# A change to a kernel

A Trainium2 kernel in Tile. Each change is traced through the code before it is run; then its result is given, and at the end why.

## The inputs

From the reference program:

~~~python
D_MODEL = 1024
BATCH = 1
SEQ = 512
DEPTH = 2
GRID_W = 64
CTX_LEN = 256
HEAD_DIM = 64
N_HEADS = D_MODEL // HEAD_DIM
HEADS_A = N_HEADS // 2
HEADS_B = N_HEADS - HEADS_A
GQA_GROUP = 4
KV_A = HEADS_A // GQA_GROUP
KV_B = HEADS_B // GQA_GROUP
WINDOW = 128
Q_BLOCK = 128
HEADS_C = D_MODEL // (2 * HEAD_DIM)
FFN_HIDDEN = ((8 * D_MODEL // 3 + 255) // 256) * 256
ROPE_THETA = 10000.0
EPS = 1e-6
NEG_INF = -1e30
N_EVEN = (DEPTH + 1) // 2
N_ODD = DEPTH // 2
EVEN_IN = (HEADS_A + 2 * KV_A + HEADS_B + 2 * KV_B) * HEAD_DIM
EVEN_OUT = (HEADS_A + HEADS_B) * HEAD_DIM
ODD_IN = 3 * 2 * HEADS_C * HEAD_DIM
ODD_OUT = HEADS_C * 2 * HEAD_DIM
kernel_name = "hybrid_dit_window_axial_diff_prefix"
_drawn_inputs = setup_inputs
def setup_inputs(seed: int = 0) -> dict:
    key = jax.random.key(seed)
    ks = jax.random.split(key, 26)
    f32 = jnp.float32
    def nrm(k, shape, s):
        return jax.random.normal(k, shape, f32) * s
    def gain(k, shape):
        return 1.0 + 0.02 * jax.random.normal(k, shape, f32)
    D, F, d = D_MODEL, FFN_HIDDEN, HEAD_DIM
    return {
        "x": nrm(ks[0], (BATCH, SEQ, D), 1.0),
        "c": nrm(ks[1], (BATCH, D), 1.0),
        "ctx": nrm(ks[2], (BATCH, CTX_LEN, D), 1.0),
        "c_ctx": nrm(ks[3], (D,), 1.0),
        "mod_w": nrm(ks[4], (DEPTH, D, 6 * D), 0.5 * D ** -0.5),
        "mod_b": nrm(ks[5], (DEPTH, 6 * D), 0.02),
        "norm_mix_w": gain(ks[6], (DEPTH, D)),
        "norm_ffn_w": gain(ks[7], (DEPTH, D)),
        "ev_w_in": nrm(ks[8], (N_EVEN, D, EVEN_IN), D ** -0.5),
        "ev_w_out": nrm(ks[9], (N_EVEN, EVEN_OUT, D), EVEN_OUT ** -0.5),
        "ev_qn_a": gain(ks[10], (N_EVEN, d)),
        "ev_kn_a": gain(ks[11], (N_EVEN, d)),
        "ev_qn_b": gain(ks[12], (N_EVEN, d)),
        "ev_kn_b": gain(ks[13], (N_EVEN, d)),
        "ev_sink_a": nrm(ks[14], (N_EVEN, HEADS_A), 0.5),
        "od_w_in": nrm(ks[15], (N_ODD, D, ODD_IN), D ** -0.5),
        "od_w_out": nrm(ks[16], (N_ODD, ODD_OUT, D), ODD_OUT ** -0.5),
        "od_qn": gain(ks[17], (N_ODD, d)),
        "od_kn": gain(ks[18], (N_ODD, d)),
        "od_lq1": nrm(ks[19], (N_ODD, d), 0.1),
        "od_lk1": nrm(ks[20], (N_ODD, d), 0.1),
        "od_lq2": nrm(ks[21], (N_ODD, d), 0.1),
        "od_lk2": nrm(ks[22], (N_ODD, d), 0.1),
        "od_subln": gain(ks[23], (N_ODD, 2 * d)),
        "ffn_w_in": nrm(ks[24], (DEPTH, D, 2 * F), D ** -0.5),
        "ffn_w_out": nrm(ks[25], (DEPTH, F, D), F ** -0.5),
    }
def setup_inputs(seed=0):
    import zlib
    import numpy as np
    out = dict(_drawn_inputs(seed))
    spreads = {}
    factors = {'norm_mix_w': 8.0,
     'norm_ffn_w': 6.625,
     'ev_qn_a': 8.0,
     'ev_kn_a': 8.0,
     'ev_qn_b': 8.0,
     'ev_kn_b': 8.0,
     'ev_sink_a': 8.0,
     'od_qn': 8.0,
     'od_kn': 8.0,
     'od_lq1': 8.0,
     'od_lk1': 8.0,
     'od_lq2': 37.516,
     'od_lk2': 8.0,
     'od_subln': 197.35}
    for name, (base, spread) in spreads.items():
        noise = np.random.default_rng([zlib.crc32(name.encode()), seed]).standard_normal(out[name].shape)
        drawn = base * np.exp(spread * noise) if base else spread * noise
        out[name] = __import__('jax').numpy.asarray(drawn.astype(out[name].dtype))
    for name, factor in factors.items():
        out[name] = (out[name] * factor).astype(out[name].dtype)
    return out
~~~

## The kernel

This version passes the check below. Parts that the changes do not touch are left out, as marked.

~~~python
import math
from contextlib import ExitStack, contextmanager
import numpy as np
import concourse.bass as bass
import concourse.tile as tile
from concourse import mybir
from concourse._compat import with_exitstack
F32 = mybir.dt.float32
F32R = mybir.dt.float32r
BF16 = mybir.dt.bfloat16
AF = mybir.ActivationFunctionType
ALU = mybir.AluOpType
AX = mybir.AxisListType
AP = bass.AP
P = 128
D = 1024
KT = D // P
SEQ = 512
CTX = 256
NT = (SEQ + CTX) // P
NTX = SEQ // P
TOK = SEQ + CTX
HD = 64
FFN = 2816
NF = FFN // P
EPS = 1e-6
NEG = -1e30
GRID_W = 64
THETA = 10000.0
CTX_FIRST = (4, 5, 0, 1, 2, 3)
WBUF = 5
PBUF = 4
MODS0 = (0, 2, 2, 0)
MODS1 = (2, 2, 2, 2, 2, 3, 3, 4, 4, 0)
LAM_INIT = 0.8 - 0.6 * math.exp(-0.3)
C_ID, C_S2, C_ONE, C_S4 = 0, 128, 130, 258
C_N = C_S4 + 4
def swap_pairs(ap):
    dims = [list(d) for d in ap.ap]
    step, n = dims[-1]
    return AP(ap.tensor, ap.offset + step, dims[:-1] + [[2 * step, n // 2], [-step, 2]])
def bc(ap, pos, n):
    dims = [list(d) for d in ap.ap]
    return AP(ap.tensor, ap.offset, dims[:pos] + [[0, n]] + dims[pos:])
def dram_rows(ap, n=P):
    return AP(ap.tensor, ap.offset, [[0, n]] + [list(d) for d in ap.ap])
@with_exitstack
def backbone(es: ExitStack, tc: tile.TileContext, x, c, ctx, c_ctx, mod_w, mod_b, norm_mix_w, norm_ffn_w,
# ... lines 49 to 52 left out
    PSUM = bass.MemoryType.PSUM
    cp = es.enter_context(tc.tile_pool(name="cp", bufs=1))
    keep = es.enter_context(tc.tile_pool(name="keep", bufs=1))
    small = es.enter_context(tc.tile_pool(name="small", bufs=6))
    dram = es.enter_context(tc.tile_pool(name="dram", bufs=1, space=bass.MemoryType.DRAM))
    p_1 = es.enter_context(tc.tile_pool(name="p_1", bufs=1, space=PSUM))
    pairs = ExitStack()
    p_sc = pairs.enter_context(tc.tile_pool(name="p_sc", bufs=2, space=PSUM, reuse_waits="tile"))
    turn = {"acc": 0, "tr": 0, "sum": 0}
    def phase_pool(name, side="left"):
        return tc.tile_pool(name=name, bufs=1, side=side, reuse_waits="tile")
    class Pool:
        def __init__(self, name, side="left"):
            self.cm = phase_pool(name, side)
            self.pool = self.cm.__enter__()
        def close(self):
            self.cm.__exit__(None, None, None)
    def raw_tile(shape, name):
        return keep.tile(shape, F32, name=name, tag="raw", bufs=2)
    def acc_tile(name, n=512, one=None):
        if one is None:
            one = turn["acc"] = 1 - turn["acc"]
        return p_1.tile([P, 512], F32, name=name, tag=f"acc{one}")[:, :n]
    def tr_tile(name, shape, dt=F32, one=None):
        if one is None:
            one = turn["tr"] = 1 - turn["tr"]
        return p_1.tile(shape, dt, name=name, tag=f"tr{one}")
    @contextmanager
    def behind(*names):
        with ExitStack() as st:
            for name in names:
                if name in turn:
                    st.enter_context(tc.issue_after(turn[name].ins))
            yield
    def f32(ap):
        return ap.bitcast(F32)
    cst = cp.tile([P, C_N], F32, name="cst")
    nc.sync.dma_start(cst, consts)
    start = Pool("start")
    rows = start.pool.tile([48, P], F32, name="rows")
# ... lines 93 to 96 left out
    brows = start.pool.tile([96, P], F32, name="brows")
    nc.scalar.dma_start(brows, mod_b.rearrange("l (k p) -> (l k) p", p=P))
    ident = cst[:, C_ID:C_ID + P]
    identr = cp.tile([P, P], F32R, name="identr")
    nc.scalar.copy(identr, ident)
    identb = cp.tile([P, P], BF16, name="identb")
    nc.scalar.copy(identb, ident)
    maskb = cp.tile([P, 2, P], BF16, name="maskb")
    mk = start.pool.tile([P, 2, P], F32, name="mk")
    nc.scalar.dma_start(mk, masks)
    nc.scalar.copy(maskb, mk)
    neghalf = cp.tile([P, 8], F32, name="neghalf")
# ... lines 109 to 112 left out
    cols = cp.tile([P, 48], F32, name="cols")
# ... lines 114 to 116 left out
    bcol = cp.tile([P, 2, 6, KT], F32, name="bcol")
    nc.vector.tensor_copy(bcol.rearrange("p l j k -> p (l j k)"), pb)
    s_pad = cp.tile([P, KT, 32], F32, name="s_pad")
# ... lines 120 to 122 left out
    def rsqrt(ss, n, inv, tag):
        r = small.tile([P, n], F32, name="rs_" + tag, tag="rs_" + tag)
        nc.gpsimd.tensor_scalar(r, ss, inv, EPS, ALU.mult, ALU.add)
        nc.gpsimd.tensor_tensor(r, r, neghalf[:, :n], ALU.pow)
        return r
    modc = [cp.tile([P, 6, KT, 2], F32, name=f"modc{l}") for l in range(2)]
    aff = [cp.tile([P, 2, KT, 2], F32, name=f"aff{l}") for l in range(2)]
    def mod_chunk(l, part, n, new_tile, pool, bank, wide=None, room=("modr", 1)):
        width, pieces = 256, 2
        c0 = part * D + n * width
        ps = p_1.tile([P, width], F32, name="mod", tag=bank) if wide is None else \
            wide.tile([P, 1024], F32, name="mod", tag="sc")[:, :width]
# ... lines 135 to 144 left out
        r = pool.tile([P, width], F32, name="modr", tag=room[0], bufs=room[1])
# ... lines 146 to 148 left out
        pc2 = p_1.tile([P, nb, 2], F32, name="modcol", tag=bank)
# ... lines 150 to 152 left out
    def mod_chunks_by_pool(chunks, pool):
        width = 256
        all_accs = []
        for l, part, n, streams in chunks:
            c0 = part * D + n * width
            accs = [pool.tile([P, width], F32, name="ma", tag="ma", bufs=4) for _ in range(streams)]
            for pc in range(2):
                w = pool.tile([P, 4, width], F32, name="modw", tag="mw", bufs=2)
                nc.sync.dma_start(
                    w, mod_w[l, pc * 4 * P:(pc + 1) * 4 * P, c0:c0 + width].rearrange("(j p) n -> p j n", p=P))
                for i, acc in reversed(list(enumerate(accs))):
                    pr = pool.tile([P, 4, width], F32, name="modp", tag="mp", bufs=1) if i else w
# ... lines 165 to 189 left out
    def add_mod(l, part, k0, k1, ps, streams):
        mc = modc[l][:, part, k0:k1, 0:streams]
        nc.vector.tensor_tensor(mc, ps, bc(bcol[:, l, part, k0:k1], 2, streams), ALU.add)
        if part in (1, 4):
            f = 0 if part == 1 else 1
            w0 = 16 + 16 * f + 8 * l
            nc.vector.scalar_tensor_tensor(aff[l][:, f, k0:k1, 0:streams], mc, 1.0,
                                           bc(cols[:, w0 + k0:w0 + k1], 2, streams), ALU.add, ALU.mult)
    gmem = {}
    def gate_mem(l, part, i):
        ps = tr_tile("gps", [KT, P])
        nc.tensor.transpose(ps, modc[l][:, part, :, i], ident)
        row = small.tile([KT, P], F32, name="grow", tag="grow", bufs=2)
        nc.vector.tensor_copy(row, ps)
        mem = gmem[l, part, i] = dram.tile([KT, P], F32, name="gmem", tag=f"gmem{l}{part}{i}")
        nc.sync.dma_start(mem, row)
    def gate_row(l, part, i, pool):
        if (l, part, i) not in gmem:
            gate_mem(l, part, i)
        g = pool.tile([P, D], F32, name=f"g{i}", tag=f"g{i}")
        with tc.issue_after(turn["load"].ins):
            nc.sync.dma_start(g, dram_rows(gmem[l, part, i].rearrange("k p -> (k p)")))
        return g
    hT = [[keep.tile([P, KT, SEQ], F32R, name=f"hT{j}", tag=f"hT{j}"), None] for j in range(2)]
    def ctx_room(shape, dtype, name):
        return [keep.tile(shape, dtype, name=f"{name}{j}", tag=f"hTc{j}") for j in range(2)]
    def open_ctx():
        for j, new in enumerate(ctx_room([P, KT, TOK - SEQ], F32R, "hTc")):
            hT[j][1] = new
    open_ctx()
    def cols_T(j, s0, s1):
        return hT[j][0][:, :, s0:s1] if s1 <= SEQ else hT[j][1][:, :, s0 - SEQ:s1 - SEQ]
    def tile_T(j, t):
        return cols_T(j, t * P, (t + 1) * P)
    def norm_steps(t, xt, l, f, pool, tags=(("nh", 2), ("nhc", 2)), room=None):
        i = 0 if t < NTX else 1
        h, hc = room or (pool.tile([P, KT, P], F32, name=name, tag=tag, bufs=n)
                         for name, (tag, n) in zip(("nh", "nhc"), tags))
        ss = small.tile([P, 1], F32, name="nss", tag="nss")
        xt = xt.rearrange("p (k c) -> p k c", c=P)
        turn["square"] = nc.scalar.activation(h, xt, AF.Square, accum_out=ss)
        r = rsqrt(ss, 1, 1.0 / D, "n")
        nc.scalar.activation(h, xt, AF.Copy, scale=r)
        yield
        for g in range(2):
            pt = tr_tile("npt", [P, 4, P])
            for k in range(4):
                turn["npt"] = nc.tensor.transpose(pt[:, k, :], h[:, 4 * g + k, :], ident)
            ks = slice(4 * g, 4 * g + 4)
            for k in range(4):
                kk = 4 * g + k
                sc, sh = aff[l][:, f, kk, i:i + 1], modc[l][:, 3 * f, kk, i:i + 1]
                if g:
                    nc.scalar.activation(hc[:, kk, :], pt[:, k, :], AF.Identity, bias=sh, scale=sc)
                else:
                    nc.vector.tensor_scalar(hc[:, kk, :], pt[:, k, :], sc, sh, ALU.mult, ALU.add)
            hi = tile_T(0, t)[:, ks]
            turn["hi"] = nc.scalar.copy(hi, hc[:, ks])
            lo = (nc.gpsimd if g else nc.vector).tensor_sub(tile_T(1, t)[:, ks], hc[:, ks], f32(hi))
            if not g:
                turn["lo"] = lo
    def norm_hT(*args, **kw):
        with tc.high_priority(300):
            for _ in norm_steps(*args, **kw):
                pass
    def unit(pool, views, shape, bufs, name, sub=None, new_tile=raw_tile):
        raw = new_tile(shape, name + "r")
        for dst, src in views(raw):
            turn["load"] = nc.sync.dma_start(dst, src)
        p_hi, p_lo = pool if isinstance(pool, tuple) else (pool, pool)
        hi = p_hi.tile(shape, F32R, name=name + "h", tag="whi", bufs=bufs)
        lo = p_lo.tile(shape, F32R, name=name + "l", tag="wlo", bufs=bufs)
        nc.scalar.copy(hi, raw)
        (sub or nc.vector).tensor_sub(lo, raw, f32(hi))
        return hi, lo
    def load_x(t, back=False):
        xt = keep.tile([P, D], F32, name=f"x{t}", tag="xo", bufs=6)
        src, t0 = (out if back else x, t) if t < NTX else (ctx, t - NTX)
        nc.sync.dma_start(xt, src[0, t0 * P:(t0 + 1) * P, :])
        return xt
    def rope_tables(pool, wq, wk):
        rp = raw_tile([P, NTX, 2, HD], "rp")
        nc.sync.dma_start(rp, rope)
        w = pool.tile([P, 2, HD], F32, name="rw", tag="rw")
# ... lines 274 to 276 left out
        tb = pool.tile([P, 2, NTX, 2, HD], F32, name="rt", tag="rt")
# ... lines 278 to 284 left out
    def head_tables(pool, wq, wk, nq, nk):
# ... lines 286 to 288 left out
        w = pool.tile([P, 2, 2, HD], F32, name="rw", tag="rw")
# ... lines 290 to 294 left out
        tb = pool.tile([P, NTX, 2, n, HD], F32, name="rt", tag="rt")
        wc = pool.tile([P, n, HD], F32, name="rc", tag="rc")
# ... lines 297 to 302 left out
    def rotate_all(raw, h0, n, t, wc, tb, pool):
        sq = pool.tile([P, n * HD], F32, name="sq", tag="qz", bufs=2)
        nc.scalar.activation(sq, raw, AF.Square)
        ss = small.tile([P, n], F32, name="qss", tag="qss")
        nc.vector.tensor_reduce(ss, sq.rearrange("p (h d) -> p h d", d=HD), AX.X, ALU.add)
        r = rsqrt(ss, n, 1.0 / HD, "q")
        y = pool.tile([P, n, HD], F32, name="qy", tag="qy", bufs=2)
        rh = raw.rearrange("p (h d) -> p h d", d=HD)
# ... lines 311 to 313 left out
        z = pool.tile([P, n, HD], F32, name="qz", tag="qz", bufs=2)
# ... lines 315 to 319 left out
    def rotate(raw, nq, nk, t, w, tb, pool):
        n = nq + nk
        sq = pool.tile([P, n * HD], F32, name="sq", tag="qz", bufs=2)
        nc.scalar.activation(sq, raw, AF.Square)
        ss = small.tile([P, n], F32, name="qss", tag="qss")
        nc.vector.tensor_reduce(ss, sq.rearrange("p (h d) -> p h d", d=HD), AX.X, ALU.add)
        r = rsqrt(ss, n, 1.0 / HD, "q")
        y = pool.tile([P, n, HD], F32, name="qy", tag="qy", bufs=2)
        rh = raw.rearrange("p (h d) -> p h d", d=HD)
# ... lines 329 to 333 left out
        z = pool.tile([P, n, HD], F32, name="qz", tag="qz", bufs=2)
# ... lines 335 to 340 left out
        return y, r
    def project(ps, t, ws, c0, c1, ks=range(KT)):
        hs = [tile_T(j, t) for j in range(2)]
        for k in ks:
            whi, wlo = ws[k // 2]
            a, b = whi[:, k % 2, c0:c1], wlo[:, k % 2, c0:c1]
            nc.tensor.matmul(ps, hs[0][:, k, :], a, start=k == 0, stop=False)
            nc.tensor.matmul(ps, hs[0][:, k, :], b, start=False, stop=False)
            nc.tensor.matmul(ps, hs[1][:, k, :], a, start=False, stop=k == KT - 1)
    def residual(xt, ps, g, n, pool=None, eng=nc.vector, rb=2):
        tmp = ps if pool is None else pool.tile([P, 512], F32, name="rtmp", tag="rtmp", bufs=rb)
        nc.vector.tensor_mul(tmp, ps, g[:, n * 512:(n + 1) * 512])
        eng.tensor_add(xt[:, n * 512:(n + 1) * 512], xt[:, n * 512:(n + 1) * 512], tmp)
    def split(pool, src, shape, tag, bufs):
        hi = pool.tile(shape, F32R, name=tag + "h", tag=tag + "h", bufs=bufs)
        lo = pool.tile(shape, F32R, name=tag + "l", tag=tag + "l", bufs=bufs)
        turn[tag] = nc.scalar.copy(hi, src), nc.vector.tensor_sub(lo, src, f32(hi))
        return hi, lo
    def weights0(b, wp, sub, new_tile=raw_tile):
        qc, kc, vc = ((b * 256, 512 + 64 * b, 640 + 64 * b) if b < 2 else
                      (768 + (b - 2) * 256, 1280 + 64 * (b - 2), 1408 + 64 * (b - 2)))
        ws = []
        for u in range(4):
            def views(raw, u=u):
                for c0, c1, s in ((0, 256, qc), (256, 320, kc), (320, 384, vc)):
                    yield raw[:, :, c0:c1], ev_w_in[0, u * 256:(u + 1) * 256, s:s + c1 - c0].rearrange(
                        "(j p) n -> p j n", p=P)
            ws.append(unit(wp, views, [P, 2, 384], WBUF, "wi", sub, new_tile))
        return ws
    def tables0(j, tabs, wp):
        tabs[j] = rope_tables(wp, *((ev_qn_a[0], ev_kn_a[0]) if j == 0 else (ev_qn_b[0], ev_kn_b[0])))
    def in_proj0(b, ws, tabs, wp, st, qp):
        wc, tb = tabs[b // 2]
        kT = st.tile([P, 2, TOK], F32R, name="kT", tag="kT")
        vv = st.tile([P, NT, HD], F32, name="vv", tag="vv")
# ... lines 376 to 378 left out
        for t in CTX_FIRST:
            ps = acc_tile("inps", 384, one=0) if b else p_sc.tile([P, 1024], F32, name="inps", tag="sc")[:, :384]
# ... lines 381 to 383 left out
            raw = wp.tile([P, 384], F32, name="qkv", tag="qkv", bufs=2)
# ... lines 385 to 388 left out
            qd = wp.tile([P, 4, 2, HD], F32R, name="qd", tag="qd", bufs=2)
            nc.scalar.copy(qd[:, :, 0, :], y[:, 0:4])
            nc.vector.tensor_sub(qd[:, :, 1, :], y[:, 0:4], f32(qd[:, :, 0, :]))
            kd = wp.tile([P, 2, 2, HD], F32R, name="kd", tag="kd", bufs=2)
# ... lines 393 to 397 left out
            def late(t=t, qd=qd, kd=kd):
                pt = tr_tile("qpt", [P, 4, P], F32R)
                for h in range(4):
                    nc.tensor.transpose(pt[:, h, :], qd[:, h].rearrange("p a d -> p (a d)"), identr)
                qt = qp.tile([P, 4, P], F32R, name="qt", tag="qt", bufs=6)
                nc.scalar.copy(qt, f32(pt))
                qs[t] = qt
                pk = tr_tile("kpt", [P, 2, P], F32R)
                for j in range(2):
                    nc.tensor.transpose(pk[:, j, :], kd[:, j].rearrange("p a d -> p (a d)"), identr)
                nc.scalar.copy(kT[:, :, t * P:(t + 1) * P], f32(pk))
# ... lines 409 to 411 left out
    def attend0(b, t, state, o_t, sink, negsink, mp):
# ... lines 413 to 429 left out
        P4 = mp.tile([P, 4, TOK], F32, name="Pt", tag="Pt", bufs=2)
        Pt = [P4[:, h, :] for h in range(4)]
        for hp in range(2):
            nm = small.tile([P, 2], F32, name="nm", tag="nm")
            sm = small.tile([P, 2], F32, name="sm", tag="sm")
            hs = 4 * b + 2 * hp
            for hh in range(2):
                sc = p_sc.tile([P, 1024], F32, name="sc", tag="sc")
# ... lines 438 to 447 left out
                if isA:
                    mx = small.tile([P, 1], F32, name="mx", tag="mx")
# ... lines 450 to 455 left out
            if isA:
                es_ = small.tile([P, 2], F32, name="es", tag="es")
# ... lines 458 to 460 left out
            rc = small.tile([P, 2], F32, name="rc", tag="rc")
# ... lines 462 to 483 left out
    def neg_lambda(mp):
        lqk = mp.tile([HD, 4], F32, name="lqk")
        for j, a in enumerate((od_lq1, od_lk1, od_lq2, od_lk2)):
            nc.sync.dma_start(lqk[:, j:j + 1], a.rearrange("o d -> d o"))
        lpr = mp.tile([HD, 2], F32, name="lpr")
# ... lines 489 to 492 left out
        lex = mp.tile([P, 2], F32, name="lex")
        nc.scalar.activation(lex, lps, AF.Exp)
        nlam = mp.tile([P, 1], F32, name="nlam")
# ... lines 496 to 498 left out
    def in_proj1(h, tabs, wp, st, wh, qp, late):
# ... lines 500 to 502 left out
            def views(raw, u=u):
                for j in range(3):
                    yield raw[:, :, j * P:(j + 1) * P], od_w_in[
                        0, u * 256:(u + 1) * 256, j * D + h * P:j * D + (h + 1) * P].rearrange(
                        "(j p) n -> p j n", p=P)
            ws.append(unit(wh, views, [P, 2, 384], WBUF, "wi", nc.gpsimd if h or u % 2 else nc.vector))
        kT = st.tile([P, 2, TOK], F32R, name="kT", tag="kT")
        vv = st.tile([P, NT, P], F32, name="vv", tag="vv")
# ... lines 511 to 513 left out
        if h == 0:
            for t in (4, 0):
                two = p_sc.tile([P, 2, 512], F32, name="inps", tag="sc")
# ... lines 517 to 523 left out
        for t in CTX_FIRST:
# ... lines 525 to 532 left out
            raw = wp.tile([P, 384], F32, name="qkv", tag="qkv", bufs=4)
# ... lines 534 to 538 left out
            if nq:
                qd = wp.tile([P, 2, 2, 2, HD], F32R, name="qd", tag="qd", bufs=3)
# ... lines 541 to 543 left out
            kd = wp.tile([P, 2, 2, HD], F32R, name="kd", tag="kd", bufs=3)
# ... lines 545 to 548 left out
            def transposes(t=t, nq=nq, qd=qd if nq else None, kd=kd):
                if nq:
# ... lines 551 to 554 left out
                    qt = qp.tile([P, 2, 2, P], F32R, name="qt", tag="qt", bufs=5)
# ... lines 556 to 565 left out
    def attend1(h, t, state, o_t, nlam, subln, mp):
        qs, kT, vv = state
        mx = small.tile([P, 2], F32, name="mx", tag="mx")
        sm = small.tile([P, 2], F32, name="sm", tag="sm")
        E = []
        for a in range(2):
            sc = p_sc.tile([P, 1024], F32, name="sc", tag="sc")
# ... lines 573 to 578 left out
            e = mp.tile([P, TOK], F32, name="e", tag="e", bufs=PBUF)
            nc.scalar.activation(e, s, AF.Exp, bias=mx[:, a:a + 1], accum_out=sm[:, a:a + 1])
            E.append(e)
        rc = small.tile([P, 2], F32, name="rc", tag="rc")
        nc.vector.reciprocal(rc, sm)
        rt = small.tile([P, 1], F32, name="rt", tag="rt")
# ... lines 585 to 589 left out
        for g0, m in ((0, 4), (4, 2)):
# ... lines 591 to 593 left out
            PT = mp.tile([P, 4, P], F32, name="PT", tag="PT", bufs=3)
# ... lines 595 to 602 left out
        nc.scalar.activation(oc, av, AF.Copy, scale=rc[:, 0:1])
        ss = small.tile([P, 1], F32, name="oss", tag="oss")
        o1 = mp.tile([P, P], F32, name="o1", tag="o1", bufs=2)
        nc.scalar.activation(o1, oc, AF.Square, accum_out=ss)
        r = rsqrt(ss, 1, 1.0 / P, "o")
        nc.vector.scalar_tensor_tensor(oc, oc, r, subln, ALU.mult, ALU.mult)
    def out_units(wp, w_out, subs=(nc.gpsimd,), rooms=(raw_tile,)):
        ws = []
        for k in range(KT):
            def views(raw, k=k):
                yield raw, w_out[0, k * P:(k + 1) * P, :]
            ws.append(unit(wp, views, [P, D], 8, "wo", subs[k % len(subs)], rooms[k % len(rooms)]))
        return ws
    class OutProj:
        def __init__(self, l, ws, o_t, xs, pool):
            self.l, self.ws, self.o_t, self.xs, self.g = l, ws, o_t, xs, {}
            for i in range(2 if l == 0 else 1):
                self.g[i] = gate_row(l, 2, i, pool)
        def operand(self, t):
            if self.xs[t] is None:
                self.xs[t] = load_x(t, self.l == 1)
            ohi, olo = tile_T(0, t), tile_T(1, t)
            if self.l == 0:
                nc.scalar.copy(ohi, self.o_t[t])
                nc.gpsimd.tensor_sub(olo, self.o_t[t], f32(ohi))
                return
            for q in range(2):
                pt = tr_tile("opt", [P, 4, P])
                for k in range(4):
                    kk = 4 * q + k
                    nc.tensor.transpose(pt[:, k, :], self.o_t[t][:, kk * P:(kk + 1) * P], ident)
                nc.scalar.copy(ohi[:, 4 * q:4 * q + 4], pt)
                nc.vector.tensor_sub(olo[:, 4 * q:4 * q + 4], pt, f32(ohi[:, 4 * q:4 * q + 4]))
        def sums(self, t, bank=None, pool=None, add=nc.vector):
            ohi, olo = tile_T(0, t), tile_T(1, t)
            for n in range(2):
                ps = acc_tile("ops", one=bank)
                for k in range(KT):
                    a, b = (z[:, n * 512:(n + 1) * 512] for z in self.ws[k])
                    nc.tensor.matmul(ps, ohi[:, k, :], a, start=k == 0, stop=False)
                    nc.tensor.matmul(ps, ohi[:, k, :], b, start=False, stop=False)
                    nc.tensor.matmul(ps, olo[:, k, :], a, start=False, stop=k == KT - 1)
                residual(self.xs[t], ps, self.g[0 if t < NTX else 1], n, pool, add, 1)
    def ffn(l, xs, ntok, wp, fp, done, mods=()):
# ... lines 647 to 650 left out
        wo, hid = [], []
        for p in range(NF // 2):
            def w_in(c0, name):
                res = []
                for u in range(2):
                    def views(raw, u=u):
                        yield raw, ffn_w_in[l, u * 512:(u + 1) * 512, c0:c0 + 256].rearrange(
                            "(j p) n -> p j n", p=P)
                    with behind(*(("square",) if p == 0 and name == "wu" and u else
                                  ("silu", "hh", "hl")[:1 if name == "wg" else 3] if p == 1 and ntok == NTX else ())):
                        res.append(unit(wp, views, [P, 4, 256], 8, name))
                return res
            wg, wu = w_in(p * 256, "wg"), w_in(FFN + p * 256, "wu")
            for j in range(2):
                def views(raw, j=j):
                    yield raw, ffn_w_out[l, (2 * p + j) * P:(2 * p + j + 1) * P, :]
                with behind(*(("hi", "lo") if p == 0 else ())):
                    wo.append(unit(wp, views, [P, D], 8, "wd"))
            for j in range(2):
                def half(w, ps, sgs, hold=KT):
                    for sg in sgs:
                        for k in range(KT):
                            whi, wlo = (z[:, k % 4, j * P:(j + 1) * P] for z in w[k // 4])
                            with behind(*(("npt",) if k >= hold else ())):
                                for a, b, q in ((whi, 0, 0), (whi, 1, 1), (wlo, 0, 2)):
                                    for s0, s1 in sg:
                                        nc.tensor.matmul(ps[:, s0:s1], a, cols_T(b, s0, s1)[:, k, :],
                                                         start=k == 0 and q == 0, stop=k == KT - 1 and q == 2)
                if p == 0 and ntok == NTX:
                    if j == 0:
                        both = [p_sc.tile([P, 2, 512], F32, name=name, tag="sc") for name in ("pg", "pu")]
# ... lines 682 to 687 left out
                elif p == 0 and j == 0:
                    pg, pu = (p_sc.tile([P, 1024], F32, name=name, tag="sc") for name in ("pg", "pu"))
# ... lines 690 to 692 left out
                else:
                    pg, pu = (p_sc.tile([P, 1024], F32, name=name, tag="sc") for name in ("pg", "pu"))
# ... lines 695 to 697 left out
                sg = fp.tile([P, n_tok], F32, name="sg", tag="sg", bufs=1)
# ... lines 699 to 705 left out
            for i, mod in enumerate(mods[0] if p == 0 and mods else ()):
                mod_chunk(*mod, lambda shape, name: fp.tile(shape, F32, name=name, tag="mw", bufs=2), fp, f"tr{i % 2}", room=("ma", 4))
# ... lines 708 to 717 left out
            for t in CTX_FIRST[:ntok] if ntok > NTX else range(ntok):
                for n in range(2):
                    if nj > 2:
                        ps = acc_tile("dps")
                    else:
                        turn["sum"] = (turn["sum"] + 1) % 4
                        ps = p_1.tile([P, 512], F32, name="dps", tag=("acc0", "tr0", "acc1", "tr1")[turn["sum"]])
                    for j in range(nj):
# ... lines 726 to 729 left out
                        nc.tensor.matmul(ps, hl, a, start=False, stop=j == nj - 1)
                    residual(xs[t], ps, g[0 if t < NTX else 1], n)
                    if p == NF // 2 - 1:
                        done(t, n)
            wo, hid = [], []
    PRODUCTS = {"P1": ("G1", "B11", 0), "P2": ("G2", "B21", 2), "P3": ("S4", "B22", 1), "P4": ("U2", "T4", 0),
                "P5": ("S1", "T1", 1), "P6": ("S2", "T2", 0), "P7": ("S3", "T3", 0)}
    QUARTERS = ("G1", "U1", "G2", "U2")
    def gate_up_blocks(l, N, H, order, raws, ring, ahead, tmp, hid, singles):
        raw, sums, ops, psum, tmps = {}, {}, {}, {}, {}
        def uses(f, p):
            return p[:2] if p in plain else PRODUCTS[p][0]
        plain = [w + th for w in QUARTERS for th in "12"]
        steps = [s for s in order if not callable(s)]
        last = {(f, uses(f, p)): i for i, (f, p) in enumerate(steps)}
        need = list(dict.fromkeys((f, uses(f, p)) for f, p in steps))
        loaded = 0
        def load(f):
            nonlocal loaded
            while loaded <= min(f, NF - 1):
                for name in QUARTERS:
                    c0 = loaded * P + (FFN if name[0] == "U" else 0)
                    u = int(name[1]) - 1
                    w = raw[loaded, name] = raws.tile([P, 4, P], F32, name="wr", tag="wr", bufs=8)
                    turn["load"] = nc.sync.dma_start(
                        w, ffn_w_in[l, u * 512:(u + 1) * 512, c0:c0 + P].rearrange("(j p) n -> p j n", p=P))
                loaded += 1
        def source(n):
            if n >= len(need):
                return
            f, name = need[n]
            load(f)
            if name[0] != "S":
                return
            if name == "S3":
                w = raw[f, "U1"]
                nc.gpsimd.tensor_sub(w, raw[f, "G1"], w)
            else:
                w = tr_tile("ws", [P, 4, P])
                a, b, op = {"S1": ((f, "U1"), (f, "U2"), ALU.add), "S2": ((f, "S1"), (f, "G1"), ALU.subtract),
                            "S4": ((f, "G2"), (f, "S2"), ALU.subtract)}[name]
                nc.vector.tensor_tensor(w, raw[a], raw[b], op)
            raw[f, name] = w
        def operand(n):
            source(n + 1)
            if n < len(need):
                w = raw[need[n]]
                hi = ring.tile([P, 4, P], F32R, name="wbh", tag="wbh", bufs=ahead)
                lo = ring.tile([P, 4, P], F32R, name="wbl", tag="wbl", bufs=ahead)
                nc.scalar.copy(hi, w)
                ops[need[n]] = hi, lo
            if n:
                f, name = need[n - 1]
                hi, lo = ops[need[n - 1]]
                (nc.gpsimd if name == "G2" else nc.vector).tensor_sub(lo, raw[need[n - 1]], f32(hi))
                if name == "U2":
                    load(f + 2)
        def bank(f, i):
            if (f, i) not in psum:
                if i == 2:
                    psum[f, 2] = acc_tile("pz")
                else:
                    psum[f, i] = singles.tile([P, 512], F32, name=f"p{i}", tag=f"p{i}")
            return psum[f, i]
        def product(f, p):
            whi, wlo = ops[f, uses(f, p)]
            if p in plain:
                b, i = f"B{p[1:]}", int(p[0] == "U")
                th = int(p[2]) - 1
                ps = bank(f, i)[:, th * N:(th + 1) * N]
                first, final = p[1] == "1", p[1] == "2"
            else:
                _, b, i = PRODUCTS[p]
                ps = bank(f, i)[:, :N]
                first, final = p in ("P1", "P2", "P5"), p in ("P2", "P3", "P4")
            for k in range(4):
                for q, (w, h) in enumerate(((whi, 0), (whi, 1), (wlo, 0))):
                    nc.tensor.matmul(ps, w[:, k, :], H[b][h][:, k, :], start=first and k == 0 and q == 0,
                                     stop=final and k == 3 and q == 2, skip_group_check=True)
            def copied(tag):
                c = tmps[f, tag] = tmp.tile([P, N], F32, name=tag, tag=tag, bufs=2)
                nc.scalar.copy(c, ps)
            def gates():
                if (f, "cg") not in tmps:
                    tmps[f, "cg"] = tmp.tile([P, 2 * N], F32, name="cg", tag="cg", bufs=2)
                return tmps[f, "cg"]
            if p == "P1":
                copied("s1")
            elif p == "P5":
                copied("s5")
            elif p == "P6":
                copied("s2")
            elif p in ("P2", "P3"):
                a, s = (0, "s1") if p == "P2" else (1, "s2")
                nc.vector.tensor_add(gates()[:, a * N:(a + 1) * N], ps, tmps[f, s])
                if p == "P3":
                    nc.scalar.activation(gates(), gates(), AF.Silu)
            elif p == "P7":
                nc.vector.tensor_add(bank(f, 0)[:, N:2 * N], ps, tmps[f, "s5"])
            elif p == "G22":
                nc.scalar.activation(gates(), bank(f, 0)[:, :2 * N], AF.Silu)
            elif p == "U22":
                nc.vector.tensor_mul(hid(f), gates(), bank(f, 1)[:, :2 * N])
            elif p == "P4":
                nc.vector.tensor_mul(hid(f), gates(), bank(f, 0)[:, :2 * N])
        source(0)
        n = i = 0
        while n <= len(need) and n < ahead:
            operand(n)
            n += 1
        for s in order:
# ... lines 841 to 844 left out
            while n <= len(need) and (n - ahead >= len(need) or last[need[n - ahead]] <= i):
# ... lines 846 to 848 left out
    def way_out1(xs, hidr, pool, singles):
        banks = [p_1.tile([P, 512], F32, name="dps", tag=tag) for tag in ("tr0", "tr1", "acc0", "acc1")]
        banks += [singles.tile([P, 512], F32, name="dps", tag=tag) for tag in ("p0", "p0", "p1", "p1")]
        places = [(t, n) for t in range(NTX) for n in range(2)]
        held = 4
        ready = {}
        def ready_hid(f):
            def views(raw):
                yield raw, ffn_w_out[1, f * P:(f + 1) * P, :]
            w = unit(pool, views, [P, D], 5, "wd")
            hi = pool.tile([P, SEQ], F32R, name="hdh", tag="hdh", bufs=5)
            lo = pool.tile([P, SEQ], F32R, name="hdl", tag="hdl", bufs=5)
            nc.scalar.copy(hi, hidr[f])
            nc.vector.tensor_sub(lo, hidr[f], f32(hi))
            ready[f] = (hi, lo), w
        def sums(f, i):
            (t, n), ps = places[i], banks[i]
            hh, hl = (z[:, t * P:(t + 1) * P] for z in ready[f][0])
            a, b = (z[:, n * 512:(n + 1) * 512] for z in ready[f][1])
            nc.tensor.matmul(ps, hh, a, start=f == 0, stop=False)
            nc.tensor.matmul(ps, hh, b, start=False, stop=False)
            nc.tensor.matmul(ps, hl, a, start=False, stop=f == NF - 1)
        g = gate_row(1, 5, 0, pool)
        for f in range(NF - held):
            ready_hid(f)
            for i in range(len(places)):
                sums(f, i)
        for f in range(NF - held, NF):
            ready_hid(f)
        for i, (t, n) in enumerate(places):
            for f in range(NF - held, NF):
                sums(f, i)
            residual(xs[t], banks[i], g, n)
            nc.sync.dma_start(out[0, t * P:(t + 1) * P, n * 512:(n + 1) * 512], xs[t][:, n * 512:(n + 1) * 512])
    class Pairs:
        def __init__(self):
            self.new = self.last = None
        def push(self, gen):
            self.flush()
            self.new, self.last = gen, self.new
            next(gen)
            if self.last:
                next(self.last)
        def step(self):
            next(self.new)
            self.flush()
        def flush(self):
            for _ in self.last or ():
                pass
            self.last = None
        def end(self):
            self.flush()
            for _ in self.new:
                pass
    class Staggered:
        def __init__(self):
            self.last = ()
        def push(self, gen):
            next(gen)
            self.flush()
            self.last = gen
        def flush(self):
            for _ in self.last:
                pass
            self.last = ()
    def start_tile(shape, name):
        return start.pool.tile(shape, F32, name=name, tag="mw", bufs=6)
    def start_mod(n):
        for part in range(2):
            mod_chunk(0, part, n, raw_tile if n == 3 and part == 0 else start_tile, start.pool, f"acc{part}", p_sc)
    wp = Pool("mw0", "right")
    xs = {t: load_x(t) for t in CTX_FIRST[:2]}
# ... lines 921 to 923 left out
    xT = start.pool.tile([P, KT, TOK], F32, name="xT")
    for t in CTX_FIRST:
        h = start.pool.tile([P, D], F32, name="nh", tag="nh", bufs=2)
        ss = small.tile([P, 1], F32, name="nss", tag="nss")
        nc.scalar.activation(h, xs[t], AF.Square, accum_out=ss)
        nc.vector.tensor_scalar(h, xs[t], rsqrt(ss, 1, 1.0 / D, "n"), None, ALU.mult)
        for g in range(2):
            pt = tr_tile("npt", [P, 4, P])
# ... lines 932 to 940 left out
        for s0, s1, ks in ((SEQ, TOK, slice(k - 1, k + 1)), (0, SEQ, slice(k, k + 1))):
# ... lines 942 to 950 left out
    at = Pool("mix0")
    sink = at.pool.tile([P, 8], F32, name="sink")
    nc.sync.dma_start(sink, dram_rows(ev_sink_a[0]))
    negsink = at.pool.tile([P, 8], F32, name="negsink")
# ... lines 955 to 961 left out
    o_t = [keep.tile([P, KT, P], F32, name=f"o{t}", tag="xo", bufs=6) for t in range(NT)]
    att = Pairs()
    for b in range(4):
        order = CTX_FIRST if b < 3 else tuple(range(NT))
# ... lines 966 to 1027 left out
    def done0(t, n):
        if n == 0:
            return
        if t < NTX:
            nc.sync.dma_start(out[0, t * P:(t + 1) * P, :], xs[t])
        norm_hT(t, xs[t], 1, 0, fp.pool, (("mw", 2), ("mp", 1)))
# ... lines 1034 to 1047 left out
    at = Pool("mix1")
    subln = at.pool.tile([P, P], F32, name="subln")
# ... lines 1050 to 1055 left out
    def stream():
        for h in range(8):
            proj = in_proj1(h, tabs, wp.pool, states[(7 - h) % 3].pool, wh, at.pool, late)
            state[h] = next(proj)
            yield from proj
    tiles = stream()
    emitted = 0
    def emit(n):
        nonlocal emitted
        while emitted < min(n, 8 * NT):
            next(tiles)
            emitted += 1
    emit(NT)
    o_t = [keep.tile([P, D], F32, name=f"o{t}", tag="xo", bufs=6) for t in range(NTX)]
    xs = [None] * NTX
    for h in range(8):
        for t in range(NTX):
            att.push(attend1(h, t, state[h], o_t, nlam, subln, at.pool))
            if h == 7 and t == 0:
# ... lines 1075 to 1082 left out
                ws = out_units(wp.pool, od_w_out, (nc.gpsimd, nc.vector), (raw_tile, raw_tile, lambda shape, name:
                               opa.pool.tile(shape, F32, name=name, tag="wor", bufs=1)))
# ... lines 1085 to 1091 left out
    for t in range(3, NTX):
        oproj.operand(t)
        oproj.sums(t)
    opa.close()
    states[0].close()
    at.close()
    wp.close()
    pairs.close()
    singles = es.enter_context(tc.tile_pool(name="singles", bufs=2, space=PSUM))
    ring = Pool("ring1")
    hop = Pool("hop1")
    hida = Pool("hida", "right")
    half = SEQ // 2
    tmp = Pool("tmp1")
    rawh = Pool("rawh1")
    rh = rawh.pool.tile([P, KT, SEQ], F32, name="rawh")
    norms = []
    for t in range(NTX):
        h = rawh.pool.tile([P, KT, P], F32, name="nh", tag="nh", bufs=2)
        norms.append(norm_steps(t, xs[t], 1, 1, None, room=(h, rh[:, :, t * P:(t + 1) * P])))
        with tc.high_priority(300):
            for _ in norms[t] if t < 3 else range(1):
                if t == 3:
                    next(norms[t])
    tc2 = ctx_room([P, KT, TOK - SEQ], F32R, "hTt")
    t1 = [hop.pool.tile([P, 4, half], F32R, name=f"t1{j}") for j in range(2)]
    cut = lambda z, kh, th: z[:, 4 * kh:4 * kh + 4, half * th:half * (th + 1)]
    whole = [hT[j][0] for j in range(2)]
    H = {f"B{kh + 1}{th + 1}": [cut(z, kh, th) for z in whole] for kh in range(2) for th in range(2)}
    H |= {"T1": t1, "T2": [z[:, 0:4, :] for z in tc2], "T3": [z[:, 4:8, :] for z in tc2], "T4": H["B12"]}
    b11, b12, b21, b22 = cut(rh, 0, 0), cut(rh, 0, 1), cut(rh, 1, 0), cut(rh, 1, 1)
    def differences():
        with tc.high_priority(300):
            for _ in norms[3]:
                pass
            for name, dst, a, b, eng in (("T1", b11, b12, b11, nc.vector), ("T2", b11, b22, b11, nc.vector),
                                         ("T3", b12, b22, b12, nc.gpsimd), ("T4", b21, b21, b11, nc.vector)):
                eng.tensor_sub(dst, a, b)
                if name != "T4":
                    split_into(H[name], dst)
    def split_into(to, src):
        hi, lo = to
        nc.scalar.copy(hi, src)
        nc.vector.tensor_sub(lo, src, f32(hi))
    def last_difference():
        with tc.high_priority(300):
            split_into(H["T4"], b21)
        rawh.close()
        hidb.append(Pool("hidb", "right"))
    hidb = []
    hidr = {}
    def hid_room(f):
        hidr[f] = (hida if f < 12 else hidb[0]).pool.tile([P, SEQ], F32, name=f"hid{f}")
        return hidr[f]
    order = [(0, w + "1") for w in QUARTERS] + [differences, (1, "P1"), (1, "P2")]
    order += [(0, w + "2") for w in QUARTERS] + [last_difference] + [(1, p) for p in ("P5", "P6", "P3", "P7")]
    for f in range(2, NF):
        order += [(f, "P1"), (f, "P5"), (f - 1, "P4")] + [(f, p) for p in ("P6", "P2", "P3", "P7")]
    order.append((NF - 1, "P4"))
    with tc.manual_schedule(engines={mybir.EngineType.PE}):
        gate_up_blocks(1, half, H, order, ring.pool, ring.pool, 9, tmp.pool, hid_room, singles)
        tmp.close()
        hop.close()
        ring.close()
        g2 = Pool("g2")
        way_out1(xs, hidr, g2.pool, singles)
    g2.close()
    hidb[0].close()
    hida.close()
def _constants():
    k = np.zeros((P, C_N), np.float32)
    p = np.arange(P)
    k[:, C_ID:C_ID + P] = np.eye(P)
    k[:, C_S2] = p % 32 == 0
    k[:, C_S2 + 1] = p % 32 == 1
    k[:, C_ONE:C_ONE + P] = 1.0
    k[:, C_S4:] = p[:, None] == 32 * np.arange(4)
    t = np.arange(SEQ)
    nf = HD // 4
    inv = np.float32(THETA) ** (-np.arange(nf, dtype=np.float32) / np.float32(nf))
    ang = np.concatenate([(t // GRID_W).astype(np.float32)[:, None] * inv,
                          (t % GRID_W).astype(np.float32)[:, None] * inv], axis=-1).astype(np.float32)
    cos, sin = np.cos(ang), np.sin(ang)
    r = np.empty((SEQ, 2, HD), np.float32)
    r[:, 0] = np.repeat(cos, 2, axis=-1)
    r[:, 1, 0::2] = -sin
    r[:, 1, 1::2] = sin
    r = np.ascontiguousarray(r.reshape(NTX, P, 2, HD).transpose(1, 0, 2, 3))
    m = np.empty((P, 2, P), np.float32)
    m[:, 0] = np.where(p[None, :] >= p[:, None], 0.0, NEG)
    m[:, 1] = np.where(p[None, :] <= p[:, None], 0.0, NEG)
    return {"consts": k, "masks": m, "rope": r}
_INS = ["x", "c", "ctx", "c_ctx", "mod_w", "mod_b", "norm_mix_w", "norm_ffn_w",
# ... lines 1185 to 1187 left out
_OUTS = [((1, SEQ, D), "float32")]
def kernel(**inputs):
# ... lines 1190 to 1196 left out
    for name in _INS:
        a = np.ascontiguousarray(inputs[name])
        arrays[f"in_{name}_dram"] = a
        args.append(nc.dram_tensor(f"in_{name}_dram", a.shape, _mybir.dt.from_np(a.dtype), kind="ExternalInput").ap())
    for i, (shape, dtype) in enumerate(_OUTS):
        dt = _mybir.dt.from_np(np.dtype(dtype))
        args.append(nc.dram_tensor(f"out_{i}_dram", shape, dt, kind="ExternalOutput").ap())
# ... lines 1204 to 1209 left out
~~~

## The check

Each version is built for the chip and then run in the instruction-level simulator with its race detector on. The run must end, and the outputs must be finite and agree with the reference within bounds. A version can fail by a data race, a semaphore race, a deadlock, NaN or inf, wrong values, a read of memory that it has not written, or a refusal by the build. The simulator fills memory that was never written with NaN and refuses most reads of bytes that still belong to an earlier tile. Tile gives a tile its slot at its first write; tiles of one tag take their slots in the order in which the code first writes them, while other ready work may be reordered; a deadlock over slots is found when the kernel is built. The race detector takes semaphore waits and drains, with what follows from them, as order. Queue order serves between TensorE's matmuls and transposes, except in the row-tile case below; on another engine it does not order a compute instruction's write after an earlier compute instruction's read, whatever the distance. It also counts as data races, when nothing orders them, two engines on one PSUM bank and 32-partition quadrant, reads included; two matmuls from different row tiles of one tiling mode into one bank and quadrant; and two Pool instructions in which different Q7 cores both read or both write the same 16 partitions, the cores being counted from each operand's start partition. A wait on an engine's compute instruction covers its earlier compute instructions. Most reads of SBUF or PSUM bytes last written under another tensor's name are refused, padding included.

## Change 1, to the kernel above

~~~diff
--- before.py
+++ after.py
@@ -225,6 +225,7 @@
         i = 0 if t < NTX else 1
         h, hc = room or (pool.tile([P, KT, P], F32, name=name, tag=tag, bufs=n)
                          for name, (tag, n) in zip(("nh", "nhc"), tags))
+        halves = hc if isinstance(hc, list) else [hc[:, 0:4], hc[:, 4:8]]
         ss = small.tile([P, 1], F32, name="nss", tag="nss")
         xt = xt.rearrange("p (k c) -> p k c", c=P)
         turn["square"] = nc.scalar.activation(h, xt, AF.Square, accum_out=ss)
@@ -240,12 +241,12 @@
                 kk = 4 * g + k
                 sc, sh = aff[l][:, f, kk, i:i + 1], modc[l][:, 3 * f, kk, i:i + 1]
                 if g:
-                    nc.scalar.activation(hc[:, kk, :], pt[:, k, :], AF.Identity, bias=sh, scale=sc)
+                    nc.scalar.activation(halves[g][:, k], pt[:, k, :], AF.Identity, bias=sh, scale=sc)
                 else:
-                    nc.vector.tensor_scalar(hc[:, kk, :], pt[:, k, :], sc, sh, ALU.mult, ALU.add)
+                    nc.vector.tensor_scalar(halves[g][:, k], pt[:, k, :], sc, sh, ALU.mult, ALU.add)
             hi = tile_T(0, t)[:, ks]
-            turn["hi"] = nc.scalar.copy(hi, hc[:, ks])
-            lo = (nc.gpsimd if g else nc.vector).tensor_sub(tile_T(1, t)[:, ks], hc[:, ks], f32(hi))
+            turn["hi"] = nc.scalar.copy(hi, halves[g])
+            lo = (nc.gpsimd if g else nc.vector).tensor_sub(tile_T(1, t)[:, ks], halves[g], f32(hi))
             if not g:
                 turn["lo"] = lo
     def norm_hT(*args, **kw):
@@ -735,7 +736,7 @@
     PRODUCTS = {"P1": ("G1", "B11", 0), "P2": ("G2", "B21", 2), "P3": ("S4", "B22", 1), "P4": ("U2", "T4", 0),
                 "P5": ("S1", "T1", 1), "P6": ("S2", "T2", 0), "P7": ("S3", "T3", 0)}
     QUARTERS = ("G1", "U1", "G2", "U2")
-    def gate_up_blocks(l, N, H, order, raws, ring, ahead, tmp, hid, singles):
+    def gate_up_blocks(l, N, H, order, next_raw, ring, ahead, tmp, hid, singles, early, first_raw):
         raw, sums, ops, psum, tmps = {}, {}, {}, {}, {}
         def uses(f, p):
             return p[:2] if p in plain else PRODUCTS[p][0]
@@ -750,7 +751,7 @@
                 for name in QUARTERS:
                     c0 = loaded * P + (FFN if name[0] == "U" else 0)
                     u = int(name[1]) - 1
-                    w = raw[loaded, name] = raws.tile([P, 4, P], F32, name="wr", tag="wr", bufs=8)
+                    w = raw[loaded, name] = (first_raw if loaded == 0 else next_raw)(name)
                     turn["load"] = nc.sync.dma_start(
                         w, ffn_w_in[l, u * 512:(u + 1) * 512, c0:c0 + P].rearrange("(j p) n -> p j n", p=P))
                 loaded += 1
@@ -774,8 +775,8 @@
             source(n + 1)
             if n < len(need):
                 w = raw[need[n]]
-                hi = ring.tile([P, 4, P], F32R, name="wbh", tag="wbh", bufs=ahead)
-                lo = ring.tile([P, 4, P], F32R, name="wbl", tag="wbl", bufs=ahead)
+                hi, lo = early[n] if n < len(early) else (
+                    ring.tile([P, 4, P], F32R, name=name, tag=name, bufs=ahead) for name in ("wbh", "wbl"))
                 nc.scalar.copy(hi, w)
                 ops[need[n]] = hi, lo
             if n:
@@ -834,7 +835,7 @@
                 nc.vector.tensor_mul(hid(f), gates(), bank(f, 0)[:, :2 * N])
         source(0)
         n = i = 0
-        while n <= len(need) and n < ahead:
+        while n <= len(need) and n < len(early) + ahead:
             operand(n)
             n += 1
         for s in order:
@@ -842,7 +843,7 @@
                 s()
                 continue
             product(*s)
-            while n <= len(need) and (n - ahead >= len(need) or last[need[n - ahead]] <= i):
+            while n <= len(need) and (n == len(need) or last[need[n - ahead]] <= i):
                 operand(n)
                 n += 1
             i += 1
@@ -1098,17 +1099,18 @@
     wp.close()
     pairs.close()
     singles = es.enter_context(tc.tile_pool(name="singles", bufs=2, space=PSUM))
+    hids = Pool("hids")
+    def slot(name, shape=(P, 4, SEQ), dtype=F32):
+        return hids.pool.tile(list(shape), dtype, name=name, tag="hid", bufs=6)
     ring = Pool("ring1")
     hop = Pool("hop1")
-    hida = Pool("hida", "right")
     half = SEQ // 2
     tmp = Pool("tmp1")
-    rawh = Pool("rawh1")
-    rh = rawh.pool.tile([P, KT, SEQ], F32, name="rawh")
+    rh = [slot(f"rawh{kh}") for kh in range(2)]
+    nh = slot("nh", (P, 2, KT, P))
     norms = []
     for t in range(NTX):
-        h = rawh.pool.tile([P, KT, P], F32, name="nh", tag="nh", bufs=2)
-        norms.append(norm_steps(t, xs[t], 1, 1, None, room=(h, rh[:, :, t * P:(t + 1) * P])))
+        norms.append(norm_steps(t, xs[t], 1, 1, None, room=(nh[:, t % 2], [z[:, :, t * P:(t + 1) * P] for z in rh])))
         with tc.high_priority(300):
             for _ in norms[t] if t < 3 else range(1):
                 if t == 3:
@@ -1119,7 +1121,7 @@
     whole = [hT[j][0] for j in range(2)]
     H = {f"B{kh + 1}{th + 1}": [cut(z, kh, th) for z in whole] for kh in range(2) for th in range(2)}
     H |= {"T1": t1, "T2": [z[:, 0:4, :] for z in tc2], "T3": [z[:, 4:8, :] for z in tc2], "T4": H["B12"]}
-    b11, b12, b21, b22 = cut(rh, 0, 0), cut(rh, 0, 1), cut(rh, 1, 0), cut(rh, 1, 1)
+    b11, b12, b21, b22 = (z[:, :, half * th:half * (th + 1)] for z in rh for th in range(2))
     def differences():
         with tc.high_priority(300):
             for _ in norms[3]:
@@ -1136,28 +1138,36 @@
     def last_difference():
         with tc.high_priority(300):
             split_into(H["T4"], b21)
-        rawh.close()
-        hidb.append(Pool("hidb", "right"))
-    hidb = []
+    first = [slot(f"first{j}", (P, 4, 4, P), F32R) for j in range(2)]
     hidr = {}
     def hid_room(f):
-        hidr[f] = (hida if f < 12 else hidb[0]).pool.tile([P, SEQ], F32, name=f"hid{f}")
+        if f % 4 == 0:
+            new = slot("hid")
+            hidr.update({f + j: new[:, j] for j in range(4)})
         return hidr[f]
+    early = [(z[:, 2 * j], z[:, 2 * j + 1]) for z in first for j in range(2)]
+    wide = []
+    def first_raw(name):
+        i = QUARTERS.index(name) % 2
+        if not i:
+            wide.append(raw_tile([P, 2, 4, P], "wr"))
+        return wide[-1][:, i]
+    def next_raw(name):
+        return ring.pool.tile([P, 4, P], F32, name="wr", tag="wr", bufs=8)
     order = [(0, w + "1") for w in QUARTERS] + [differences, (1, "P1"), (1, "P2")]
     order += [(0, w + "2") for w in QUARTERS] + [last_difference] + [(1, p) for p in ("P5", "P6", "P3", "P7")]
     for f in range(2, NF):
         order += [(f, "P1"), (f, "P5"), (f - 1, "P4")] + [(f, p) for p in ("P6", "P2", "P3", "P7")]
     order.append((NF - 1, "P4"))
     with tc.manual_schedule(engines={mybir.EngineType.PE}):
-        gate_up_blocks(1, half, H, order, ring.pool, ring.pool, 9, tmp.pool, hid_room, singles)
+        gate_up_blocks(1, half, H, order, next_raw, ring.pool, 9, tmp.pool, hid_room, singles, early, first_raw)
         tmp.close()
         hop.close()
         ring.close()
         g2 = Pool("g2")
         way_out1(xs, hidr, g2.pool, singles)
     g2.close()
-    hidb[0].close()
-    hida.close()
+    hids.close()
 def _constants():
     k = np.zeros((P, C_N), np.float32)
     p = np.arange(P)
~~~

### Trace

1. The diff, hunk by hunk.
 - `norm_steps` gains `halves`. The `hc` accesses become `halves[g][:, k]` and `halves[g]`.
 - `gate_up_blocks` takes `next_raw`, `early` and `first_raw`. Block 0's raw weights go through `first_raw`.
 - `operand` takes hi/lo from `early` for n < 4, and from the ring otherwise (`wbh`, `wbl`, 9 slots each).
 - The prologue bound becomes `n < len(early) + ahead`, and the refill guard becomes `n == len(need) or ...`.
 - Pools `hida`, `rawh` and `hidb` become one pool `hids`, tag `hid`, 6 slots. `rawh0`, `rawh1`, `nh`, `first0`, `first1` and the hid groups live there.
 - `last_difference` no longer closes or opens pools. The closing sequence changes.

2. `norm_steps`. Other callers pass a tile, so `halves` is two slices of 4 k-blocks, and `halves[g][:, k]` equals the old `hc[:, 4g+k, :]`. For the room list, `z[:, :, t*P:(t+1)*P]` of `[P, 4, 512]` is `[P, 4, 128]`, and index k gives `[P, 128]`. `b11, b12, b21, b22` unpack as rh[0] th 0, 1 and then rh[1] th 0, 1, matching the old cuts. `nh[:, t % 2]` is `[P, 8, 128]`. Each of its bytes is written by the Square before the transposes read it. Shapes and producers hold.

3. Space. Before: ring 16 + 18 + 18 = 52 KiB, hop 8, tmp 10, rawh 16 + 8 = 24 and hida 24, total 118 KiB. After: hids 6 × 8 = 48, with ring 52, hop 8 and tmp 10, again 118 KiB. In the last phase g2 is 40 + 20 + 4 = 64, and 64 + 48 = 112, under 118. Pools close tmp, hop, ring, then g2, hids, which is last in, first out.

4. Tag `hid`. Tiles by first write: nh, rawh0, rawh1, first0, first1, hid0, and then hid groups 4, 8, 12, 16, 20. Six groups live to the end: one in the sixth slot, five in slots given up by nh, rawh0, rawh1, first0 and first1. All five of those have their last readers by the end of block 0 and the difference splits. Count 6 against `bufs=6` closes.

5. `first_raw`. `QUARTERS.index(name) % 2` is 0, 1, 0, 1, so G1/U1 share one raw tile and G2/U2 the other. Each is `[P, 2, 4, P]`, 4 KiB, the size of the other raw tiles, in 2 slots. Blocks 1 and 2 take the 8 `wr` slots. `load(3)` comes in `operand(13)`, after block 1's raw readers in operands up to 13. No fault in the raws.

6. The list `need`. Steps: 0–3 are (0, G11, U11, G21, U21), 4 is (1, P1), 5 is (1, P2), 6–9 are block 0's second halves, 10–13 are (1, P5, P6, P3, P7), 14 is (2, P1), 15 is (2, P5), 16 is (1, P4), 17 is (2, P6). Distinct operands: 0–3 block 0; 4 (1,G1); 5 (1,G2); 6 (1,S1); 7 (1,S2); 8 (1,S4); 9 (1,S3); 10 (2,G1); 11 (2,S1); 12 (1,U2); 13 (2,S2); 14 (2,G2); 15 (2,S4).

7. The prologue now runs `operand(0)` to `operand(12)`. Operands 0–3 use `early`, and 4–12 take all 9 `wbh` slots. Each operand begins with `source(n + 1)`, so `operand(12)` calls `source(13)`, which executes `w = tr_tile("ws", [P, 4, P])` for (2,S2). Is that PSUM tile finished with before the next user of its tag?

8. Its readers. `nc.scalar.copy(hi, w)` for n = 13 is in `operand(13)`. The S4 subtraction and the lo subtraction come in `operand(14)`. `operand(13)` is emitted under `last[need[n - ahead]] <= i`: need[13 − 9] = need[4] = (1,G1), last used at step 4. Its hi is the tenth `wbh` tile, so it needs the slot of (1,G1), which the matmuls of (1, P1) must release first.

9. The users of `tr0`/`tr1` in between. `order` places `differences` after step 3 and before (1, P1). `differences` runs `for _ in norms[3]`, whose remaining part takes two `tr_tile("npt", ...)` tiles. From S1(1) with turn a: S1(1) a, S2(1) b, S4(1) a, S1(2) b, S2(2) a, npt g=0 b, npt g=1 a. The tags have one buffer each (pool `bufs=1`). Two successive npt tiles cover both tags whatever the starting turn, so one of them must follow S2(2) in its slot.

10. npt g=0 follows S1(2), whose readers are S2(2), the hi copy of `operand(11)` and the lo of `operand(12)`. None waits on a later matmul, so that tile gets its slot. npt g=1 follows S2(2), which stays held until the copy of `operand(13)`.

11. Can (1, P1) go ahead of npt g=1? The generator runs inside `with tc.manual_schedule(engines={mybir.EngineType.PE}):`, under which TensorE keeps the order in which the code issues. The npt transposes are issued in `differences`, ahead of (1, P1). The Trainium skill's TensorE page also says matmuls start in program order, with only weight loads pulled ahead. So (1, P1) stays behind the blocked transposes.

12. The cycle: npt g=1 waits for S2(2)'s slot; S2(2) waits for the hi copy of need[13]; that copy waits for the `wbh` slot of (1,G1); that slot waits for (1, P1); (1, P1) waits behind npt g=1 on TensorE. Reordering ScalarE or VectorE work does not help, since the copy lacks a destination.

13. Did the old prologue have the same shape? It ran operands 0–8, with sources up to need[9], and its last tr tile was S4(1). That tile's hi copy was in `operand(8)`, with a ring slot. Its lo subtraction was emitted in `operand(9)`, after `differences`, but wrote an already allocated `wbl` tile, so VectorE could run it early. No PE step stood between. Extending the prologue by four operands moves S1(2) and S2(2) ahead of `differences` while the ring still has only 9 slots, and that creates the dependency.

14. Remaining place: the guard `n == len(need)`. The final `operand(len(need))` only does the last lo subtraction, on an allocated tile, so it is harmless. Ring indices are consistent, since ring tile n − 4 reuses that of n − 9 − 4 and the guard tests need[n − 9]. Lines 841–842 and 846 of `gate_up_blocks` are partly visible in the hunk, and the callable branch is `s()` then `continue`, with no operand call.

15. Weighing. Space, shapes, the `hid` slots and the raw loads hold up. The slot cycle of step 12 rests on printed lines and occurs on every schedule that keeps PE order. The forecast is a deadlock over slots, found when the kernel is built; residual doubt lies in how manual PE order treats the high-priority transposes.

Verdict before the run: it deadlocks (chance of passing: 8 in 100).

### Result

The version deadlocked.

~~~text
DeadlockException: Deadlock detected!
Tile wdr_17888 (needed by I-17889, InstDMACopy from kernel.py::259) is waiting for a slot of tag 'raw' of pool 'keep' (bufs=2); all of that tag's slots are held by wdr_17820, wdr_17854.
Tile wbh_14840 (needed by I-14842, InstTensorCopy from kernel.py::780) is waiting for a slot of tag 'wbh' (without tag= or offset=, a tile's tag is its name) of pool 'ring1' (bufs=9); all of that tag's slots are held by wbh_14688, wbh_14702, wbh_14708, wbh_14714, wbh_14719, wbh_14723, wbh_14729, wbh_14733, wbh_14739.
Tile npt_14804 (needed by I-14805, InstMatmult from kernel.py::238) is waiting for a slot of tag 'tr1' of pool 'p_1' (bufs=1); all of that tag's slots are held by ws_14737.
Tile wr_15044 (needed by I-15045, InstDMACopy from kernel.py::755) is waiting for a slot of tag 'wr' (without tag= or offset=, a tile's tag is its name) of pool 'ring1' (bufs=8); all of that tag's slots are held by wr_14694, wr_14696, wr_14698, wr_14844, wr_14846, wr_14848, wr_14850, wr_15042.
If the tiles on a line above must be live at the same time, raise bufs= for their tag or give some of them another tag.
  line 1214, in kernel: with _tile.TileContext(nc, schedule_with_timeline_sim=True) as tc:
~~~

## Trying a fix

Steps 7 to 12 found this fault. The message's `npt_14804` waits for `tr1`, held by `ws_14737`, which is S2(2); `wbh_14840` is operand 13's hi tile, with all nine `wbh` slots held. The `wr` and `raw` lines are later work blocked behind these. The prologue must stop before block 2's sums take PSUM.

~~~diff
--- before.py
+++ after.py
@@ -836,5 +836,5 @@
         source(0)
         n = i = 0
-        while n <= len(need) and n < len(early) + ahead:
+        while n <= len(need) and n <= ahead:
             operand(n)
             n += 1
~~~

The prologue now emits operands 0 to 9, so its sources end at need[10] and no block 2 sum precedes `differences`. S4(1) has its lo subtraction in operand 9, so both npt tiles get slots. Operands 10 to 12 follow steps 7 to 9, ahead of their uses from step 14 on, and operand 13 follows (1, P1). The early tiles and the shared `hid` slots stay. The remaining risk is a fault in `hids` or the raw tiles that the deadlock hid. Chance of passing: 86 in 100.

The patched version passed the check.

The pass confirms that the slot cycle is gone and that no further fault stops this version; it was not run on a chip. The patch cures the fault but gives up issuing operands 10 to 12 before `differences`. "must stop before block 2's sums take PSUM" is false: by step 10, S1(2) could stay ahead, though that was not run; S2(2) closed the cycle. For operands 10 to 12 the refill guard tests early operands, which hold no ring slot. Letting them through for that reason alone would not be safe: they would be issued after step 0, ahead of `differences`, and operand 12 would bring S2(2) and the cycle back.

## Why change 1 failed

A tile waits until every reader of the tile before it in its slot has finished; the check's rules, the message and the code bear this out. Where TensorE is to write the waiting tile under `manual_schedule`, which keeps its order, and such a reader needs a ring slot that only later TensorE work frees, the issue order closes a cycle. Before the change the prologue ended at `operand(8)`, whose last `ws` tile was S4(1), and its readers needed no later matmul.

On a chip. The build stops while the instructions are being ordered, so no program exists and nothing reaches a chip.

The trace in hindsight. Steps 7 to 12 decided it, and the counts of operands, `tr` turns and 118 KiB recount correctly. False wording in step 13: "wrote an already allocated `wbl` tile". The tile gets its slot at its first write, and that subtraction is the first write; it was free to run because it takes the ninth of 9 slots. Step 14's "on an allocated tile" errs the same way. Step 11 rested on the name `manual_schedule`, with TensorE order assumed despite high priority; the result supports that reading. Step 14's loop is printed in the hunk but for line 841. Step 5 calls 4 KiB the size of the other raw tiles; some are smaller, such as `rp` at 2 KiB, which does no harm. The patched version passed with the pools, the `hid` slots and the raw loads as the change left them, which agrees with steps 2 to 5 on them.

To carry over. When a prologue that fills a ring is lengthened, list every tile it now writes whose slot later PE work waits for, and check that its readers need no ring slot that only PE work behind that wait can free.
